# A change to a kernel

A Trainium2 kernel in raw Bass. Each change is traced through the code before it is run; then its result is given, and at the end why.

## The inputs

From the reference program:

~~~python
D_MODEL = 2048
BATCH = 1
SEQ = 256
DEPTH = 2
N_MIXERS = 2
N_HEADS = 16
HEAD_DIM = D_MODEL // N_HEADS
DSA_KV_HEADS = 4
DSA_GROUP = N_HEADS // DSA_KV_HEADS
IDX_HEADS = 16
IDX_DIM = 128
TOPK_MAX = 256
Q_BLOCK = 128
D_FF = 5632
CONV_WIDTH = 3
ROPE_THETA = 10000.0
NORM_EPS = 1e-6
N_A_LAYERS = (DEPTH + 1) // 2
N_B_LAYERS = DEPTH // 2
DSA_Q_COLS = N_HEADS * HEAD_DIM
DSA_KV_COLS = DSA_KV_HEADS * HEAD_DIM
DSA_QI_COLS = IDX_HEADS * IDX_DIM
DSA_KI_COLS = IDX_DIM
DSA_WI_COLS = IDX_HEADS
DSA_IN_COLS = DSA_Q_COLS + 2 * DSA_KV_COLS + DSA_QI_COLS + DSA_KI_COLS + DSA_WI_COLS
kernel_name = "hybrid_stickbreaking_dsa_convffn"
_drawn_inputs = setup_inputs
def setup_inputs(seed: int = 0) -> dict:
    key = jax.random.key(seed)
    ks = jax.random.split(key, 16)
    f32 = jnp.float32
    def nrm(k, shape, fan_in):
        return jax.random.normal(k, shape, f32) * (fan_in ** -0.5)
    def gain(k, shape):
        return 1.0 + 0.02 * jax.random.normal(k, shape, f32)
    return {
        "x": jax.random.normal(ks[0], (BATCH, SEQ, D_MODEL), f32),
        "attn_norm_g": gain(ks[1], (DEPTH, D_MODEL)),
        "ffn_norm_g": gain(ks[2], (DEPTH, D_MODEL)),
        "sb_w_qkv": nrm(ks[3], (N_A_LAYERS, D_MODEL, 3 * N_HEADS * HEAD_DIM), D_MODEL),
        "sb_w_o": nrm(ks[4], (N_A_LAYERS, N_HEADS * HEAD_DIM, D_MODEL), N_HEADS * HEAD_DIM),
        "dsa_w_in": nrm(ks[5], (N_B_LAYERS, D_MODEL, DSA_IN_COLS), D_MODEL),
        "dsa_q_norm_g": gain(ks[6], (N_B_LAYERS, HEAD_DIM)),
        "dsa_k_norm_g": gain(ks[7], (N_B_LAYERS, HEAD_DIM)),
        "dsa_ik_norm_g": gain(ks[8], (N_B_LAYERS, IDX_DIM)),
        "dsa_w_o": nrm(ks[9], (N_B_LAYERS, N_HEADS * HEAD_DIM, D_MODEL), N_HEADS * HEAD_DIM),
        "ffn_w_up": nrm(ks[10], (DEPTH, D_MODEL, 2 * D_FF), D_MODEL),
        "ffn_conv_w": nrm(ks[11], (DEPTH, CONV_WIDTH, 2 * D_FF), CONV_WIDTH),
        "ffn_conv_b": 0.01 * jax.random.normal(ks[12], (DEPTH, 2 * D_FF), f32),
        "ffn_w_down": nrm(ks[13], (DEPTH, D_FF, D_MODEL), D_FF),
    }
def setup_inputs(seed=0):
    import zlib
    import numpy as np
    out = dict(_drawn_inputs(seed))
    spreads = {}
    factors = {'dsa_q_norm_g': 8.0, 'dsa_k_norm_g': 8.0, 'dsa_ik_norm_g': 3.512, 'ffn_conv_b': 3.808}
    for name, (base, spread) in spreads.items():
        noise = np.random.default_rng([zlib.crc32(name.encode()), seed]).standard_normal(out[name].shape)
        drawn = base * np.exp(spread * noise) if base else spread * noise
        out[name] = __import__('jax').numpy.asarray(drawn.astype(out[name].dtype))
    for name, factor in factors.items():
        out[name] = (out[name] * factor).astype(out[name].dtype)
    return out
~~~

## The kernel

This version passes the check below. Parts that the changes do not touch are left out, as marked.

~~~python
from contextlib import ExitStack
import numpy as np
import concourse.bass as bass
from concourse import mybir
F32 = mybir.dt.float32
F32R = mybir.dt.float32r
ALU = mybir.AluOpType
ACT = mybir.ActivationFunctionType
AX = mybir.AxisListType
P = 128
D = 2048
T = 256
KT = D // P
FF = 5632
FT = FF // P
NH = 16
PAIRS = NH // 2
KVH = 4
TOPK = min(256, T // 4)
EPS = 1e-6
ATT_SCALE = float(P) ** -0.5
WI_SCALE = float(P) ** -0.5 * float(NH) ** -0.5
BIG = 1e30
PIECE = 1024
RING = 4
QKV0 = PAIRS * 12
WO = 4 * 8
# ... lines 28 to 36 stand in the diff
V_CONV = 4 * KT
V_DSA = V_CONV + 2 * UPG * 32
NV = V_DSA + 3
C_TRI, C_ONE, C_AVG, C_ID, C_SBM, C_CM, C_COS, C_SIN = 0, 128, 256, 384, 512, 640, 1024, 1280
NC = 1536
def build(nc, x_in, w_all, vecs_in, consts_in, out):
    with ExitStack() as ctx:
# ... lines 44 to 47 left out
        psum = ctx.enter_context(nc.psum_tensor("psum", [P, 8, 512], F32))
# ... lines 49 to 52 left out
        xg = sb("xg", [P, KT, 2 * T], F32R)
        vecs = sb("vecs", [P, NV + 1])
        avg_d = sb("avg_d", [P, P])
        rs = sb("rs", [P, T + 2])
# ... lines 57 to 65 left out
        idr = sb("idr", [P, P], F32R, att_ctx)
# ... lines 67 to 78 left out
        v_all = sb("v_all", [P, 2, 512], F32, l1)
        v_cur = sb("v_cur", [P, 2, P], F32, l1)
        k_all = sb("k_all", [P, KVH, T], F32, l1)
        ki = sb("ki", [P, T], F32, l1)
        tu = sb("tu", [P, 2, T], F32, l1)
        usq = sb("usq", [P, 2, T], F32, l1)
        rsn = sb("rsn", [P, 2, T], F32, l1)
        ra = sb("ra", [P, 2, T], F32, l1)
        rb = sb("rb", [P, 2, T], F32, l1)
        qr = sb("qr", [P, 2, T], F32, l1)
        rl = sb("rl", [P, 2, 384], F32, l1)
        score = sb("score", [P, 384], F32, l1)
        work = sb("work", [P, 384], F32, l1)
        cum = sb("cum", [P, 384], F32, l1)
        ones = sb("ones", [P, 256], F32, l1)
# ... lines 94 to 102 left out
        rope_c = sb("rope_c", [P, 3, T], F32, l1)
        rope_s = sb("rope_s", [P, 3, T], F32, l1)
        wi_t = sb("wi_t", [P, T], F32, l1)
        wi_s = sb("wi_s", [P, 2, NH], F32, l1)
        rcs = sb("rcs", [P, 2], F32, l1)
        raw_full = [sem(f"raw_full{s}") for s in range(RING)]
        hi_ready, lo_ready, piece_used = sem("hi_ready"), sem("lo_ready"), sem("piece_used")
        gains_in, vecs_in_s, avg_in, cst_in = sem("gains_loaded"), sem("vecs_loaded"), sem("avg_loaded"), sem("cst_loaded")
        x_loaded = [sem(f"x_loaded{g}") for g in range(4)]
        stored, pads_zero, ones_set = sem("stored"), sem("pads_zero"), sem("ones_set")
        acc_free, b_copied = sem("acc_free"), sem("b_copied")
        x_ready, sq_ready, sqsum_ready = sem("x_ready"), sem("sq_ready"), sem("sqsum_ready")
        xhi_ready, xg_ready = sem("xhi_ready"), sem("xg_ready")
        stat_ready, root_ready, rs_ready = sem("stat_ready"), sem("root_ready"), sem("rs_ready")
        rsq_ready, id_ready = sem("rsq_ready"), sem("id_ready")
# ... lines 118 to 125 left out
        v1_ready, vcur_ready = sem("v1_ready"), sem("vcur_ready")
        tables_ready = sem("tables_ready")
        wi_copied, wi_sum, wi_turned, rcs_s, wis_ready = (sem(n) for n in ("wi_copied", "wi_sum", "wi_turned", "rcs_s", "wis_ready"))
        rb_copied, rb_sum, rb_u, rb_sq = sem("rb_copied"), sem("rb_sum"), sem("rb_u"), sem("rb_sq")
        ms_ready, ln_ready, rsn_ready = sem("ms_ready"), sem("ln_ready"), sem("rsn_ready")
        terms, roped, qr_ready = sem("terms"), sem("roped"), sem("qr_ready")
        lg_ready, rl_ready, sc_half, sc_ready = sem("lg_ready"), sem("rl_ready"), sem("sc_half"), sem("sc_ready")
# ... lines 133 to 137 left out
        avg_h, ident = cst[:, C_AVG:C_AVG + P], cst[:, C_ID:C_ID + P]
        cmask = cst[:, C_CM:C_CM + 384]
        cos_t, sin_t = cst[:, C_COS:C_COS + T], cst[:, C_SIN:C_SIN + T]
# ... lines 141 to 168 left out
        def _(act):
            def split(c, i=None, per=0):
                if c >= NPIECES:
                    return
                act.wait_ge(raw_full[c % RING], times(i, 16 * per // RING) + 16 * (c // RING + 1))
                if c >= RING or i is not None:
                    act.wait_ge(piece_used, times(i, per) + c - RING + 1)
                act.copy(w_hi[:, c % RING, :], raw[:, c % RING, :]).then_inc(hi_ready, 1)
            def norm(m, g):
# ... lines 178 to 180 left out
                else:
                    act.wait_ge(x_ready, n - 4 + 1)
                for k in range(4):
                    act.activation(xg[:, 4 * g + k, 0:T], xres[:, 4 * g + k, :], ACT.Copy, scale=gain(m, 4 * g + k)).then_inc(xhi_ready, 1)
                if m == 0:
                    split(g)
                if not (m == 0 and g == 0):
                    act.wait_ge(sqsum_ready, n)
                act.activation(conv[:, :, :], xres[:, 4 * g:4 * g + 4, :], ACT.Square).then_inc(sq_ready, 1)
            def root(m, bank):
                act.wait_ge(stat_ready, m + 1)
# ... lines 192 to 204 stand in the diff
                            norm(m, g - 1)
                    copy_b(4 * (m - 1) + g, 4 * (g % 2), base + g * per + per - 1)
            eps_ap = vecs[:, NV:NV + 1]
            act.dma_start(vecs[:, 0:V_CONV], vecs_in[:, 0:V_CONV]).then_inc(gains_in, 16)
# ... lines 209 to 212 left out
            act.dma_start(vecs[:, V_CONV:], vecs_in[:, V_CONV:]).then_inc(vecs_in_s, 16)
            act.dma_start(cst[:, :], consts_in[:, 0:NC]).then_inc(cst_in, 16)
# ... lines 215 to 217 left out
            def l0_ab(j):
                act.wait_ge(la_ready, j + 1)
                if not isinstance(j, int) or j > 0:
                    act.wait_ge(o_ready, j)
                act.activation(aw[:, :, :], psum[:, 5:7, 0:384], ACT.Exp).then_inc(a_ready, 1)
            def l0_out(j):
                act.wait_ge(o_ready, j + 1)
# ... lines 225 to 231 stand in the diff
                    if e == 2 and first:
                        root(0, 7)
                        act.preload_act_table_set("natural_log_exp_and_others")
                    if e == 2 and not first:
                        l0_out(j - 1)
                    if e == 3:
                        act.wait_ge(piece_used, n0 + 4)
                        if not first:
                            act.wait_ge(q_ready, j)
                        act.copy(tq[:, :, :], psum[:, 0:2, T:2 * T]).then_inc(qb_copied, 1)
                    if e == 7:
                        act.wait_ge(piece_used, n0 + 8)
                        if not first:
                            act.wait_ge(k_ready, j)
                        act.copy(tk[:, :, :], psum[:, 2:4, T:2 * T]).then_inc(kb_copied, 1)
# ... lines 247 to 277 left out
            def up_slot(layer, i, e, base):
# ... lines 279 to 284 left out
                if e in (8, 16):
                    act.wait_ge(up_scaled, u + 1)
                    for k in range(4):
                        last = act.activation(conv[:, k, :], upad[:, k, 0:T], ACT.Identity,
                                              scale=conv_scalars(layer, i, val, k, 0), bias=conv_scalars(layer, i, val, k, 3))
# ... lines 290 to 296 left out
            def mlp_layer(layer):
                base = BASE_WO[layer] + WO
# ... lines 299 to 308 left out
                with act.Fori(0, UPG) as i:
                    for e in range(7, 23):
                        split(base + e + RING, i, 16)
                        up_slot(layer, i, e, base)
# ... lines 313 to 333 stand in the diff
                    act.wait_ge(qr_ready, B)
                act.copy(tu[:, 0:nh, :], psum[:, bank0:bank0 + nh, T:2 * T]).then_inc(rb_copied, 1)
                if nb is not None:
                    act.wait_ge(rb_u, nb + 1)
                    act.activation(usq[:, 0:nh, :], tu[:, 0:nh, :], ACT.Square).then_inc(rb_sq, 1)
            def norm_scale(nh, nb):
                act.wait_ge(ms_ready, nb + 1)
                act.activation(rsn[:, 0:nh, :], psum[:, 5, 0:nh * T].rearrange("p (h t) -> p h t", h=nh), ACT.Ln, bias=eps_ap).then_inc(ln_ready, 1)
                act.wait_ge(ln_ready, nb + 1)
                act.activation(rsn[:, 0:nh, :], rsn[:, 0:nh, :], ACT.Exp, scale=-0.5).then_inc(rsn_ready, 1)
            def relu(t):
                act.wait_ge(lg_ready, t + 1)
                act.wait_ge(sc_ready, t + 1)
                act.activation(rl[:, :, :], psum[:, 6:8, 0:384], ACT.Relu).then_inc(rl_ready, 1)
            def exps(t):
                act.wait_ge(nm_ready, t + 1)
                for h in range(2):
                    for th in range(2):
                        c = slice(at[th], at[th] + width[th])
                        last = act.activation(pr[:, h, c], psum[:, 6 + h, c], ACT.Exp, bias=nmx[:, th, h:h + 1], scale=ATT_SCALE,
                                              accum_out=sums[:, th, h:h + 1])
                last.then_inc(p_ready, 1)
            def prt_copy(t):
                act.wait_ge(tr_ready, t + 1)
                act.copy(prt[:, :, :], psum[:, 6:8, 0:384]).then_inc(pt_ready, 1)
            def out_hi(t):
                act.wait_ge(av_ready, t + 1)
# ... lines 361 to 384 stand in the diff
                        prt_copy(t_soft)
                    if e == 3:
# ... lines 387 to 420 stand in the diff
            def split(c, i=None, per=0):
                if c >= NPIECES:
                    return
                dve.wait_ge(hi_ready, times(i, per) + c + 1)
                dve.tensor_tensor(w_lo[:, c % RING, :], raw[:, c % RING, :], f32(w_hi[:, c % RING, :]), ALU.subtract).then_inc(lo_ready, 1)
            def norm(m, g):
# ... lines 427 to 431 left out
                last.then_inc(xg_ready, 1)
# ... lines 433 to 435 left out
                dve.tensor_reduce(gates[:, g, :], conv[:, :, :].rearrange("p k t -> p t k"), AX.X, ALU.add).then_inc(sqsum_ready, 1)
            def recip(m):
                dve.wait_ge(root_ready, m + 1)
                dve.reciprocal(rs[:, :], rs[:, :]).then_inc(rs_ready, 1)
            def add_group(o, g, bank0):
                dve.wait_ge(b_copied, o + 1)
# ... lines 442 to 450 stand in the diff
                        if g and e == 1 and m < 4:
                            norm(m, g - 1)
                    add_group(4 * (m - 1) + g, g, 4 * (g % 2))
# ... lines 454 to 457 left out
            def l0_out(j):
                dve.wait_ge(att_hi, j + 1)
                dst = att[:, bass.ds(2 * j, 2), :]
                dve.tensor_tensor(dst[:, :, T:2 * T], psum[:, 7, :].rearrange("p (h t) -> p h t", h=2), f32(dst[:, :, 0:T]),
                                  ALU.subtract).then_inc(att_ready, 1)
            def over_heads(ap, n=2):
                return ap.unsqueeze(1).to_broadcast([P, n, T])
# ... lines 465 to 499 left out
            def up_slot(layer, i, e):
# ... lines 501 to 519 left out
                if e == 20:
                    dve.wait_ge(h_hi, f + 1)
                    dst = hid[:, bass.ds(4 * i, 4), :]
                    dve.tensor_tensor(dst[:, :, T:2 * T], gates[:, :, :], f32(dst[:, :, 0:T]), ALU.subtract).then_inc(h_ready, 1)
            def mlp_layer(layer):
                base = BASE_WO[layer] + WO
# ... lines 526 to 529 left out
                for e in range(7):
# ... lines 531 to 533 left out
                    if e == 4:
                        recip(m)
                        dve.wait_ge(rs_ready, m + 1)
                with dve.Fori(0, UPG) as i:
                    for e in range(7, 23):
                        split(base + e + RING, i, 16)
# ... lines 540 to 604 stand in the diff
                        c = slice(at[th], at[th] + width[th])
                        last = dve.scalar_tensor_tensor(out=score[:, c], in0=rl[:, h, c], scalar=wi_s[:, th, bass.ds(2 * t + h, 1)],
                                                        in1=score[:, c], op0=ALU.mult, op1=ALU.add)
                    last.then_inc(sc_ready if h else sc_half, 1)
# ... lines 609 to 613 left out
            def mask_scores():
                dve.wait_ge(sc_ready, PAIRS + 1)
                link(dve.tensor_tensor(score[:, :], score[:, :], cmask, ALU.add))
                link(dve.tensor_copy(work[:, :], score[:, :]))
            def top_rounds(th, lo, hi):
                w = work[:, at[th]:at[th] + width[th]]
                for r in range(lo, hi):
                    link(dve.max(top8[:, th, :], w))
                    if r < TOPK // 8 - 1:
                        link(dve.match_replace(w, top8[:, th, :], w, -3e38))
            def select(th):
# ... lines 625 to 636 left out
            def maxes(t):
                dve.wait_ge(s_ready, t + 1)
                for th in range(2):
                    last = dve.tensor_reduce(mx[:, th, :], psum[:, 6:8, at[th]:at[th] + width[th]], AX.X, ALU.max)
                last.then_inc(mx_ready, 1)
                dve.wait_ge(mx_ready, t + 1)
                dve.tensor_scalar(nmx[:, :, :], mx[:, :, :], -ATT_SCALE, None, ALU.mult).then_inc(nm_ready, 1)
            def normalise(t):
                dve.wait_ge(p_ready, t + 1)
                dve.reciprocal(rc[:, :, :], sums[:, :, :]).then_inc(rc_ready, 1)
                dve.wait_ge(rc_ready, t + 1)
                for h in range(2):
                    for th in range(2):
                        c = slice(at[th], at[th] + width[th])
                        last = dve.tensor_scalar(pr[:, h, c], pr[:, h, c], rc[:, th, h:h + 1], None, ALU.mult)
                last.then_inc(pn_ready, 1)
            def out_lo(t):
                dve.wait_ge(att_hi, PAIRS + t + 1)
# ... lines 655 to 668 stand in the diff
                for th in range(2):
# ... lines 670 to 686 stand in the diff
                        if t_av is not None:
# ... lines 688 to 735 stand in the diff
            def mm(o, lhsT, rhs, start=False):
                return pe.matmul(o, lhsT, rhs, start=start, stop=True, skip_group_check=True)
            def proj(c, i, per, bank0, act_in, kts, k0_, cols, first):
                pe.wait_ge(lo_ready, times(i, per) + c + 1)
                s = c % RING
                for ct in range(cols // P):
                    for kk in range(kts):
                        w = slice(kk * cols + ct * P, kk * cols + (ct + 1) * P)
                        k = k0_ + kk
                        mm(psum[:, bank0 + ct, :], w_hi[:, s, w], act_in[:, k, :], first and kk == 0)
                        last = mm(psum[:, bank0 + ct, 0:T], w_lo[:, s, w], act_in[:, k, 0:T])
                last.then_inc(piece_used, 1)
            def proj_tokens(c, i, per, places, kts, k0_, cols, first):
                pe.wait_ge(lo_ready, times(i, per) + c + 1)
# ... lines 750 to 760 left out
            def stat(m, bank):
                pe.wait_ge(sqsum_ready, 4 * (m + 1))
                if m == 0:
                    pe.wait_ge(avg_in, 16)
                for g in range(4):
                    mm(psum[:, bank, 0:T], avg_d[:, :], gates[:, g, :], g == 0)
                for th in range(2):
                    for g in range(4):
                        last = mm(psum[:, bank, T + th:T + th + 1], gates[:, g, th * P:(th + 1) * P], avg_d[:, 0:1])
                last.then_inc(stat_ready, 1)
            def out_groups(base, layer, per, src, n0, ready, tail=None):
# ... lines 772 to 810 left out
            def l0_pair(j, i, per, first):
                c0 = 0 if i is not None else 12 * j
                for e in range(12):
                    kind, q = e // 4, e % 4
# ... lines 815 to 845 left out
            def up_body(layer, i, fi, base, m):
                for e in range(16):
                    if e % 8 == 0:
                        pe.wait_ge(acc_free, GROUPS * layer + 3 + 2 * i + e // 8)
                    if m is not None and e < 8 and e % 2 == 0:
                        pe.wait_ge(xg_ready, 4 * m + e // 2 + 1)
# ... lines 852 to 854 left out
                    if m is not None and e == 4:
                        pe.wait_ge(acc_free, GROUPS * layer + 4)
                        stat(m, 4)
            def mlp_layer(layer):
                base = BASE_WO[layer] + WO
                up_body(layer, 0, None, base, 1 + 2 * layer)
                with pe.Fori(1, UPG) as i:
                    up_body(layer, i, i, base, None)
# ... lines 863 to 882 stand in the diff
                    pe.wait_ge(rsn_ready, nb)
                mm(psum[:, 5, 0:nh * T], avg_h, usq[:, 0:nh, :], True).then_inc(ms_ready, 1)
            def turn_wi():
                pe.wait_ge(wi_sum, 1)
                for th in range(2):
                    last = pe.transpose(psum[:, 4, th * P:(th + 1) * P], wi_t[:, th * P:(th + 1) * P], ident)
                last.then_inc(wi_turned, 1)
            def logits(t):
                pe.wait_ge(qr_ready, t + 2)
                if not (isinstance(t, int) and t == 0):
                    pe.wait_ge(rl_ready, t)
                for h in range(2):
                    mm(psum[:, 6 + h, 0:P], qr[:, h, 0:P], ki[:, 0:P], True)
                    last = mm(psum[:, 6 + h, P:384], qr[:, h, P:T], ki[:, :])
                last.then_inc(lg_ready, 1)
# ... lines 898 to 910 left out
            def transposes(t):
                pe.wait_ge(pn_ready, t + 1)
                for h in range(2):
                    for o, c in ((0, 0), (1, 1), (2, 2)):
                        last = pe.transpose(psum[:, 6 + h, o * P:(o + 1) * P], pr[:, h, c * P:(c + 1) * P], ident)
                last.then_inc(tr_ready, 1)
            def values(t, n_v):
                pe.wait_ge(pt_ready, t + 1)
                pe.wait_ge(vcur_ready, n_v)
                pe.wait_ge(att_ready, PAIRS + t)
                o = psum[:, 4, :].rearrange("p (h t) -> p h t", h=2)
# ... lines 922 to 938 stand in the diff
                    if e == 3:
                        if t_log is not None:
                            logits(t_log)
                        if t_tr is not None:
# ... lines 943 to 970 stand in the diff
                    pe.wait_ge(rb_sum, 19)
                pe.wait_ge(att_ready, PAIRS + e + 1)
            out_groups(BASE_WO[1], 1, 8, att, 0, wo1_ready, l1_tail)
            mlp_layer(1)
def _pieces(w, kts, cols):
    k, n = w.shape
    return w.reshape(k // (P * kts), kts, P, n // cols, cols).transpose(3, 0, 2, 1, 4).reshape(n // cols, k // (P * kts), P, PIECE)
# ... lines 978 to 994 left out
def kernel(x, attn_norm_g, ffn_norm_g, sb_w_qkv, sb_w_o, dsa_w_in, dsa_q_norm_g, dsa_k_norm_g, dsa_ik_norm_g, dsa_w_o,
# ... lines 996 to 1001 left out
    flat = lambda *p: [q.reshape(-1, P, PIECE) for q in p]
    qkv = [_pieces(a["qkv"][0][:, n * D:(n + 1) * D], 4, 256) for n in range(3)]
    win = a["win"][0]
    kv = KVH * P
    q, k, v, qi, kk, wi = np.split(win, np.cumsum([D, kv, kv, D, P]), axis=1)
    def mlp(layer):
# ... lines 1008 to 1016 stand in the diff
    taps = np.concatenate([a["cw"], a["cb"][:, None]], axis=1)
    taps = taps.reshape(2, 4, 2, UPG, 4, P).transpose(5, 0, 3, 2, 4, 1).reshape(P, -1)
    dsa = [a[n][0] for n in ("qg", "kg", "ig")]
    vecs = np.concatenate(gains + [taps, np.stack(dsa, axis=1), np.full((P, 1), EPS, np.float32)], axis=1)
# ... lines 1021 to 1034 left out
~~~

## The check

Each version is built for the chip and then run in the instruction-level simulator with its race detector on. The run must end, and the outputs must be finite and agree with the reference within bounds. A version can fail by a data race, a semaphore race, a deadlock, NaN or inf, wrong values, a read of memory that it has not written, or a refusal by the build. The simulator fills memory that was never written with NaN and refuses most reads of bytes that still belong to an earlier tile.

## Change 1, to the kernel above

~~~diff
--- before.py
+++ after.py
@@ -28,9 +28,14 @@
 UPG = FF // 512
 UP = UPG * 16
 DN = 4 * (FT // 2)
-L1V, L1KI, L1QI, L1K, L1Q = 8, 4, PAIRS * 4, 8, PAIRS * 4
-BASE_WO = (QKV0, QKV0 + WO + UP + DN + L1V + L1KI + L1QI + L1K + L1Q)
 BASE_L1 = QKV0 + WO + UP + DN
+L1_QI0 = BASE_L1
+L1_KI = L1_QI0 + 4
+L1_QI = L1_KI + 4
+L1_V = L1_QI + 4 * (PAIRS - 1)
+L1_K = L1_V + 8
+L1_Q = L1_K + 8
+BASE_WO = (QKV0, L1_Q + 4 * PAIRS)
 NPIECES = BASE_WO[1] + WO + UP + DN
 GROUPS = 4 + 2 * UPG + 4
 V_GAIN = 0
@@ -192,13 +197,15 @@
                 act.activation(rs[:, :], psum[:, bank, 0:T + 2], ACT.Sqrt, bias=eps_ap).then_inc(root_ready, 1)
             def copy_b(group, bank0, last_piece):
                 act.wait_ge(piece_used, last_piece + 1)
-                act.wait_ge(x_ready, group) if group else None
+                if group:
+                    act.wait_ge(x_ready, group)
                 act.copy(part[:, :, :], psum[:, bank0:bank0 + 4, T:2 * T]).then_inc(b_copied, 1)
-            def out_groups(base, per, m, e0=0, tail=None):
+            def out_groups(base, per, m, e0=0, tail=None, head=None):
                 for g in range(4):
                     for e in range(e0 if g == 0 else 0, per):
-                        c = base + g * per + e
-                        split(c + RING)
+                        if head and g == 0:
+                            head(e)
+                        split(base + g * per + e + RING)
                         if tail and g == 0:
                             tail(e)
                         if g and e == 0 and m < 4:
@@ -225,7 +232,7 @@
                 act.copy(att[:, bass.ds(2 * j, 2), 0:T], psum[:, 7, :].rearrange("p (h t) -> p h t", h=2)).then_inc(att_hi, 1)
             def l0_pair(j, i, per, first):
                 for e in range(12):
-                    split((0 if i is not None else 0) + e + RING + (0 if i is not None else 12 * j), i, per)
+                    split((0 if i is not None else 12 * j) + e + RING, i, per)
                     n0 = 12 * j
                     if e == 0 and not first:
                         l0_ab(j - 1)
@@ -313,21 +320,6 @@
                 out_groups(base + UP, FT // 2, 2 + 2 * layer, 7)
             mlp_layer(0)
             act.dma_start(cst[:, :], consts_in[:, 0:NC]).then_inc(cst_in, 16)
-            for e in range(8):
-                split(BASE_L1 + e + RING)
-                if e == 0:
-                    norm(2, 3)
-                    act.wait_ge(cst_in, 32)
-                    act.copy(idr[:, :], ident).then_inc(id_ready, 1)
-                if e == 4:
-                    root(2, 4)
-                    act.preload_act_table_set("natural_log_exp_and_others")
-                if e == 7:
-                    act.wait_ge(piece_used, BASE_L1 + 8)
-                    act.wait_ge(rs_ready, 3)
-                    for st in range(2):
-                        last = act.activation(v_all[:, st, :], psum[:, st, :], ACT.Copy, scale=rs[:, T + st:T + st + 1])
-                    last.then_inc(v1_ready, 1)
             def evac(B, bank0, nh, last_piece, nb):
                 act.wait_ge(piece_used, last_piece + 1)
                 if not (isinstance(B, int) and B == 0):
@@ -361,24 +353,31 @@
                 act.copy(att[:, bass.ds(2 * t, 2), 0:T], psum[:, 4, :].rearrange("p (h t) -> p h t", h=2)).then_inc(att_hi, 1)
             def set_v(g):
                 act.copy(v_cur[:, :, :], v_all[:, :, bass.ds(g * P, P)]).then_inc(vcur_ready, 1)
-            kbase = BASE_L1 + L1V
-            for e in range(2):
-                split(kbase + e + RING)
-            evac(0, 2, 1, kbase + 1, 0)
-            for e in range(2, 4):
-                split(kbase + e + RING)
-            act.wait_ge(piece_used, kbase + 4)
+            for e in range(4):
+                split(L1_QI0 + e + RING)
+                if e == 0:
+                    norm(2, 3)
+                    act.wait_ge(cst_in, 32)
+                    act.copy(idr[:, :], ident).then_inc(id_ready, 1)
+            evac(0, 0, 2, L1_QI0 + 3, None)
+            for e in range(4):
+                split(L1_KI + e + RING)
+                if e == 0:
+                    root(2, 4)
+                    act.preload_act_table_set("natural_log_exp_and_others")
+                if e == 1:
+                    evac(1, 2, 1, L1_KI + 1, 0)
+            act.wait_ge(piece_used, L1_KI + 4)
             act.copy(wi_t[:, :], psum[:, 3, T:2 * T]).then_inc(wi_copied, 1)
-            qibase = kbase + L1KI
             def block1(B, i, per, par, nb, prev_norm, t_relu, t_soft, t_av, base, v_g=None):
                 for e in range(4):
-                    split(base + e + RING, i, per)
-                    if e == 0 and t_relu is not None:
-                        relu(t_relu)
                     if e == 0 and v_g is not None:
                         set_v(v_g)
                     if e == 0 and t_soft is not None:
                         exps(t_soft)
+                    if e == 0 and t_relu is not None:
+                        relu(t_relu)
+                    split(base + e + RING, i, per)
                     if e == 1 and prev_norm is not None:
                         norm_scale(prev_norm[1], prev_norm[0])
                     if e == 2 and t_soft is not None:
@@ -387,34 +386,42 @@
                         evac(B, 2 * par, 2, base + times(i, per) + 3, nb)
                         if t_av is not None:
                             out_hi(t_av)
-            block1(1, None, 0, 0, None, (0, 1), None, None, None, qibase)
-            block1(2, None, 0, 1, None, None, None, None, None, qibase + 4)
+            block1(2, None, 0, 0, None, (0, 1), None, None, None, L1_QI)
             with act.Fori(0, 3) as i:
-                block1(3 + 2 * i, i, 8, 0, None, None, 2 * i, None, None, qibase + 8)
-                block1(4 + 2 * i, i, 8, 1, None, None, 2 * i + 1, None, None, qibase + 12)
-            block1(9, None, 0, 0, 1, None, 6, None, None, qibase + 32)
-            block1(10, None, 0, 1, 2, (1, 2), 7, None, None, qibase + 36)
-            block1(11, None, 0, 0, 3, (2, 2), None, None, None, qibase + 40)
-            block1(12, None, 0, 1, 4, (3, 2), None, None, None, qibase + 44)
+                block1(3 + 2 * i, i, 8, 1, None, None, 2 * i, None, None, L1_QI + 4)
+                block1(4 + 2 * i, i, 8, 0, None, None, 2 * i + 1, None, None, L1_QI + 8)
+            for e in range(8):
+                if e % 4 == 0:
+                    relu(6 + e // 4)
+                split(L1_V + e + RING)
+            act.wait_ge(piece_used, L1_V + 8)
+            for st in range(2):
+                last = act.activation(v_all[:, st, :], psum[:, 2 + st, :], ACT.Copy, scale=rs[:, T + st:T + st + 1])
+            last.then_inc(v1_ready, 1)
+            block1(9, None, 0, 0, 1, None, None, None, None, L1_K)
+            block1(10, None, 0, 1, 2, (1, 2), None, None, None, L1_K + 4)
+            block1(11, None, 0, 0, 3, (2, 2), None, None, None, L1_Q)
+            block1(12, None, 0, 1, 4, (3, 2), None, None, None, L1_Q + 4)
             with act.Fori(0, 3) as i:
-                block1(13 + 2 * i, i, 8, 0, 5 + 2 * i, (4 + 2 * i, 2), None, 2 * i, 2 * i, qibase + 48, v_g=i)
-                block1(14 + 2 * i, i, 8, 1, 6 + 2 * i, (5 + 2 * i, 2), None, 2 * i + 1, 2 * i + 1, qibase + 52)
-            def l1_tail(e):
+                block1(13 + 2 * i, i, 8, 0, 5 + 2 * i, (4 + 2 * i, 2), None, 2 * i, 2 * i, L1_Q + 8, v_g=i)
+                block1(14 + 2 * i, i, 8, 1, 6 + 2 * i, (5 + 2 * i, 2), None, 2 * i + 1, 2 * i + 1, L1_Q + 12)
+            def l1_head(e):
                 if e == 0:
                     set_v(3)
                     exps(6)
+                if e == 3:
+                    exps(7)
+            def l1_tail(e):
                 if e == 1:
                     norm_scale(2, 10)
+                    prt_copy(6)
                 if e == 2:
-                    prt_copy(6)
-                if e == 3:
                     out_hi(6)
                 if e == 4:
-                    exps(7)
-                if e == 6:
                     prt_copy(7)
+                if e == 5:
                     out_hi(7)
-            out_groups(BASE_WO[1], 8, 3, 0, l1_tail)
+            out_groups(BASE_WO[1], 8, 3, 0, l1_tail, l1_head)
             mlp_layer(1)
         @block.vector
         def _(dve):
@@ -442,9 +449,11 @@
                 dve.tensor_tensor(part[:, :, :], psum[:, bank0:bank0 + 4, 0:T], part[:, :, :], ALU.add).then_inc(acc_free, 1)
                 dve.wait_ge(acc_free, GROUPS * (o // 8) + (4 + 2 * UPG) * (o // 4 % 2) + g + 1)
                 dve.tensor_tensor(xres[:, 4 * g:4 * g + 4, :], xres[:, 4 * g:4 * g + 4, :], part[:, :, :], ALU.add).then_inc(x_ready, 1)
-            def out_groups(base, per, m, e0=0, tail=None):
+            def out_groups(base, per, m, e0=0, tail=None, head=None):
                 for g in range(4):
                     for e in range(e0 if g == 0 else 0, per):
+                        if head and g == 0:
+                            head(e)
                         split(base + g * per + e + RING)
                         if tail and g == 0:
                             tail(e)
@@ -540,65 +549,48 @@
                         up_slot(layer, i, e)
                 out_groups(base + UP, FT // 2, 2 + 2 * layer, 7)
             mlp_layer(0)
-            for e in range(8):
-                split(BASE_L1 + e + RING)
-                if e == 1:
-                    norm(2, 3)
-                if e == 2:
-                    dve.wait_ge(cst_in, 32)
-                    for n in range(3):
-                        dve.tensor_scalar(rope_c[:, n, :], cos_t, vecs[:, V_DSA + n:V_DSA + n + 1], None, ALU.mult)
-                        last = dve.tensor_scalar(rope_s[:, n, :], sin_t, vecs[:, V_DSA + n:V_DSA + n + 1], None, ALU.mult)
-                    last.then_inc(tables_ready, 1)
-                    dve.memset(score[:, :], 0.0).then_inc(sc_ready, 1)
-                    dve.memset(ones[:, :], 1.0).then_inc(ones_set, 1)
-                    dve.wait_ge(ones_set, 1)
-                    dve.wait_ge(tables_ready, 1)
-                if e == 4:
-                    recip(2)
-                    dve.wait_ge(rs_ready, 3)
-                    dve.tensor_scalar(rcs[:, :], rs[:, T:T + 2], WI_SCALE, None, ALU.mult).then_inc(rcs_s, 1)
             def evac(B, bank0, nh, nb):
                 dve.wait_ge(rb_copied, B + 1)
                 dve.tensor_tensor(tu[:, 0:nh, :], psum[:, bank0:bank0 + nh, 0:T], tu[:, 0:nh, :], ALU.add).then_inc(rb_sum, 1)
                 if nb is not None:
                     dve.wait_ge(rb_sum, B + 1)
                     dve.tensor_tensor(tu[:, 0:nh, :], tu[:, 0:nh, :], over_heads(rs[:, 0:T], nh), ALU.mult).then_inc(rb_u, 1)
-            def rope(B, nh, nb, c_t, s_t, dst, after=None):
-                if nb is None:
-                    dve.wait_ge(rb_sum, B + 1)
-                else:
-                    dve.wait_ge(rb_u, nb + 1)
-                dve.tensor_tensor(ra[:, 0:nh, :], tu[:, 0:nh, :], over_heads(c_t, nh), ALU.mult)
-                for lo, hi in ((0, P // 2), (P // 2, 0)):
-                    last = dve.tensor_tensor(rb[hi:hi + P // 2, 0:nh, :], tu[lo:lo + P // 2, 0:nh, :],
-                                             s_t[lo:lo + P // 2, :].unsqueeze(1).to_broadcast([P // 2, nh, T]), ALU.mult)
-                last.then_inc(terms, 1)
-                dve.wait_ge(terms, B + 1)
-                if after is not None:
-                    dve.wait_ge(*after)
-                if nb is None:
-                    dve.tensor_tensor(dst, ra[:, 0:nh, :], rb[:, 0:nh, :], ALU.add).then_inc(qr_ready, 1)
-                else:
-                    dve.tensor_tensor(ra[:, 0:nh, :], ra[:, 0:nh, :], rb[:, 0:nh, :], ALU.add).then_inc(roped, 1)
-                    dve.wait_ge(roped, nb + 1)
-                    dve.wait_ge(rsn_ready, nb + 1)
-                    dve.tensor_tensor(dst, ra[:, 0:nh, :], rsn[:, 0:nh, :], ALU.mult).then_inc(qr_ready, 1)
-            def rope_prev(B, kind, nb=None):
+            def rope(B, nh, nb, c_t, s_t, dst, after=None, parts=(0, 1)):
+                if 0 in parts:
+                    if nb is None:
+                        dve.wait_ge(rb_sum, B + 1)
+                    else:
+                        dve.wait_ge(rb_u, nb + 1)
+                    dve.tensor_tensor(ra[:, 0:nh, :], tu[:, 0:nh, :], over_heads(c_t, nh), ALU.mult)
+                    for lo, hi in ((0, P // 2), (P // 2, 0)):
+                        last = dve.tensor_tensor(rb[hi:hi + P // 2, 0:nh, :], tu[lo:lo + P // 2, 0:nh, :],
+                                                 s_t[lo:lo + P // 2, :].unsqueeze(1).to_broadcast([P // 2, nh, T]), ALU.mult)
+                    last.then_inc(terms, 1)
+                    dve.wait_ge(terms, B + 1)
+                    if nb is not None:
+                        dve.tensor_tensor(ra[:, 0:nh, :], ra[:, 0:nh, :], rb[:, 0:nh, :], ALU.add).then_inc(roped, 1)
+                if 1 in parts:
+                    if after is not None:
+                        dve.wait_ge(*after)
+                    if nb is None:
+                        dve.tensor_tensor(dst, ra[:, 0:nh, :], rb[:, 0:nh, :], ALU.add).then_inc(qr_ready, 1)
+                    else:
+                        dve.wait_ge(roped, nb + 1)
+                        dve.wait_ge(rsn_ready, nb + 1)
+                        dve.tensor_tensor(dst, ra[:, 0:nh, :], rsn[:, 0:nh, :], ALU.mult).then_inc(qr_ready, 1)
+            def rope_prev(B, kind, nb=None, parts=(0, 1)):
                 if kind == "ki":
                     rope(B, 1, nb, rope_c[:, 2, :], rope_s[:, 2, :], ki[:, :].unsqueeze(1))
                 elif kind == "qi":
-                    first = isinstance(B, int) and B == 1
+                    first = isinstance(B, int) and B == 0
                     rope(B, 2, None, cos_t, sin_t, qr[:, :, :], None if first else (lg_ready, B - 1))
                 elif kind == "k":
                     rope(B, 2, nb, rope_c[:, 1, :], rope_s[:, 1, :], k_all[:, 2 * (B - 9):2 * (B - 9) + 2, :])
                 else:
                     after = (lg_ready, 8) if isinstance(B, int) and B == 11 else (s_ready, B - 11)
-                    rope(B, 2, nb, rope_c[:, 0, :], rope_s[:, 0, :], qr[:, :, :], after)
+                    rope(B, 2, nb, rope_c[:, 0, :], rope_s[:, 0, :], qr[:, :, :], after, parts)
             def add_scores(t):
                 dve.wait_ge(rl_ready, t + 1)
-                if isinstance(t, int) and t == 0:
-                    dve.wait_ge(wis_ready, 1)
                 for h in range(2):
                     dve.wait_ge(sc_half if h else sc_ready, t + 1)
                     for th in range(2):
@@ -655,14 +647,6 @@
                 dst = att[:, bass.ds(2 * t, 2), :]
                 dve.tensor_tensor(dst[:, :, T:2 * T], psum[:, 4, :].rearrange("p (h t) -> p h t", h=2), f32(dst[:, :, 0:T]),
                                   ALU.subtract).then_inc(att_ready, 1)
-            kbase = BASE_L1 + L1V
-            for e in range(2):
-                split(kbase + e + RING)
-            evac(0, 2, 1, 0)
-            for e in range(2, 4):
-                split(kbase + e + RING)
-            dve.wait_ge(wi_copied, 1)
-            dve.tensor_tensor(wi_t[:, :], psum[:, 3, 0:T], wi_t[:, :], ALU.add).then_inc(wi_sum, 1)
             def index_weights():
                 dve.wait_ge(wi_turned, 1)
                 dve.wait_ge(rcs_s, 1)
@@ -670,17 +654,42 @@
                     last = dve.tensor_scalar(wi_s[:, th, :], psum[:, 4, th * P:th * P + NH], rs[:, T + th:T + th + 1], rcs[:, th:th + 1],
                                              ALU.mult, ALU.mult)
                 last.then_inc(wis_ready, 1)
-            qibase = kbase + L1KI
+                dve.wait_ge(wis_ready, 1)
+            for e in range(4):
+                split(L1_QI0 + e + RING)
+                if e == 1:
+                    norm(2, 3)
+                if e == 2:
+                    dve.wait_ge(cst_in, 32)
+                    for n in range(3):
+                        dve.tensor_scalar(rope_c[:, n, :], cos_t, vecs[:, V_DSA + n:V_DSA + n + 1], None, ALU.mult)
+                        last = dve.tensor_scalar(rope_s[:, n, :], sin_t, vecs[:, V_DSA + n:V_DSA + n + 1], None, ALU.mult)
+                    last.then_inc(tables_ready, 1)
+                    dve.memset(score[:, :], 0.0).then_inc(sc_ready, 1)
+                    dve.memset(ones[:, :], 1.0).then_inc(ones_set, 1)
+                    dve.wait_ge(ones_set, 1)
+                    dve.wait_ge(tables_ready, 1)
+            evac(0, 0, 2, None)
+            for e in range(4):
+                split(L1_KI + e + RING)
+                if e == 0:
+                    recip(2)
+                    dve.wait_ge(rs_ready, 3)
+                    dve.tensor_scalar(rcs[:, :], rs[:, T:T + 2], WI_SCALE, None, ALU.mult).then_inc(rcs_s, 1)
+                    rope_prev(0, "qi")
+                if e == 1:
+                    evac(1, 2, 1, 0)
+            dve.wait_ge(wi_copied, 1)
+            dve.tensor_tensor(wi_t[:, :], psum[:, 3, 0:T], wi_t[:, :], ALU.add).then_inc(wi_sum, 1)
             def block1(B, i, per, par, nb, prev, t_score, t_soft, t_av, base, extra=None):
                 for e in range(4):
+                    if e == 0 and t_soft is not None:
+                        maxes(t_soft)
+                        normalise(t_soft)
                     split(base + e + RING, i, per)
                     if e == 0 and t_score is not None:
                         add_scores(t_score)
-                    if e == 0 and t_soft is not None:
-                        maxes(t_soft)
-                    if e == 1 and t_soft is not None:
-                        normalise(t_soft)
-                    if e == 1:
+                    if e == 1 and prev is not None:
                         rope_prev(B - 1, *prev)
                     if e == 3:
                         evac(B, 2 * par, 2, nb)
@@ -688,48 +697,52 @@
                             out_lo(t_av)
                     if extra is not None:
                         extra(e)
+            block1(2, None, 0, 0, None, ("ki", 0), None, None, None, L1_QI, lambda e: index_weights() if e == 2 else None)
+            with dve.Fori(0, 3) as i:
+                block1(3 + 2 * i, i, 8, 1, None, ("qi",), 2 * i, None, None, L1_QI + 4)
+                block1(4 + 2 * i, i, 8, 0, None, ("qi",), 2 * i + 1, None, None, L1_QI + 8)
+            for e in range(8):
+                split(L1_V + e + RING)
+                if e % 4 == 0:
+                    add_scores(6 + e // 4)
+                if e == 1:
+                    rope_prev(8, "qi")
+                if e == 4:
+                    mask_scores()
+                if e >= 5:
+                    top_rounds(1, 2 * (e - 5), 2 * (e - 4))
             def topk_a(e):
                 if e == 0:
-                    mask_scores()
+                    top_rounds(1, 6, 8)
                 if e == 2:
-                    top_rounds(1, 0, 4)
+                    top_rounds(0, 0, 4)
             def topk_b(e):
                 if e == 0:
-                    top_rounds(1, 4, 8)
+                    top_rounds(0, 4, 8)
                 if e == 2:
-                    top_rounds(0, 0, 8)
+                    select(0)
             def topk_c(e):
                 if e == 0:
-                    select(0)
+                    select(1)
+            block1(9, None, 0, 0, 1, None, None, None, None, L1_K, topk_a)
+            block1(10, None, 0, 1, 2, ("k", 1), None, None, None, L1_K + 4, topk_b)
+            block1(11, None, 0, 0, 3, ("k", 2), None, None, None, L1_Q, topk_c)
+            block1(12, None, 0, 1, 4, ("q", 3), None, None, None, L1_Q + 4)
+            with dve.Fori(0, 3) as i:
+                block1(13 + 2 * i, i, 8, 0, 5 + 2 * i, ("q", 4 + 2 * i), None, 2 * i, 2 * i, L1_Q + 8)
+                block1(14 + 2 * i, i, 8, 1, 6 + 2 * i, ("q", 5 + 2 * i), None, 2 * i + 1, 2 * i + 1, L1_Q + 12)
+            def l1_head(e):
+                if e in (0, 3):
+                    maxes(6 + e // 3)
+                    normalise(6 + e // 3)
+            def l1_tail(e):
+                if e in (0, 1):
+                    rope_prev(18, "q", 10, (e,))
                 if e == 2:
-                    select(1)
-            block1(1, None, 0, 0, None, ("ki", 0), None, None, None, qibase, lambda e: index_weights() if e == 2 else None)
-            block1(2, None, 0, 1, None, ("qi",), None, None, None, qibase + 4)
-            with dve.Fori(0, 3) as i:
-                block1(3 + 2 * i, i, 8, 0, None, ("qi",), 2 * i, None, None, qibase + 8)
-                block1(4 + 2 * i, i, 8, 1, None, ("qi",), 2 * i + 1, None, None, qibase + 12)
-            block1(9, None, 0, 0, 1, ("qi",), 6, None, None, qibase + 32)
-            block1(10, None, 0, 1, 2, ("k", 1), 7, None, None, qibase + 36, topk_a)
-            block1(11, None, 0, 0, 3, ("k", 2), None, None, None, qibase + 40, topk_b)
-            block1(12, None, 0, 1, 4, ("q", 3), None, None, None, qibase + 44, topk_c)
-            with dve.Fori(0, 3) as i:
-                block1(13 + 2 * i, i, 8, 0, 5 + 2 * i, ("q", 4 + 2 * i), None, 2 * i, 2 * i, qibase + 48)
-                block1(14 + 2 * i, i, 8, 1, 6 + 2 * i, ("q", 5 + 2 * i), None, 2 * i + 1, 2 * i + 1, qibase + 52)
-            def l1_tail(e):
-                if e == 0:
-                    maxes(6)
-                if e == 1:
-                    normalise(6)
-                    rope_prev(18, "q", 10)
-                if e == 3:
                     out_lo(6)
-                if e == 4:
-                    maxes(7)
                 if e == 5:
-                    normalise(7)
-                if e == 6:
                     out_lo(7)
-            out_groups(BASE_WO[1], 8, 3, 0, l1_tail)
+            out_groups(BASE_WO[1], 8, 3, 0, l1_tail, l1_head)
             mlp_layer(1)
         @block.tensor
         def _(pe):
@@ -863,20 +876,6 @@
                 out_groups(base + UP, layer, FT // 2, hid, 4 + 2 * UPG,
                            lambda e: pe.wait_ge(h_ready, UPG * layer + e // 2 + 1))
             mlp_layer(0)
-            pe.wait_ge(acc_free, GROUPS - 1)
-            for e in range(8):
-                if e % 2 == 0:
-                    pe.wait_ge(xg_ready, 8 + e // 2 + 1)
-                proj_tokens(BASE_L1 + e, None, 0, ((psum[:, 0, :], True), (psum[:, 1, :], True)), 2, 2 * e, 512, e == 0)
-                if e == 4:
-                    pe.wait_ge(acc_free, GROUPS)
-                    stat(2, 4)
-            kbase = BASE_L1 + L1V
-            for e in range(2):
-                proj(kbase + e, None, 0, 2, xg, 8, 8 * e, P, e == 0)
-            for e in range(2):
-                proj(kbase + 2 + e, None, 0, 3, xg, 8, 8 * e, P, e == 0)
-            qibase = kbase + L1KI
             def mean_squares(nh, nb):
                 pe.wait_ge(rb_sq, nb + 1)
                 if not (isinstance(nb, int) and nb == 0):
@@ -922,17 +921,17 @@
                 mm(o, v_cur[:, 0, :], prt[:, :, 0:T], True)
                 mm(o[:, :, P:T], v_cur[:, 1, :], prt[:, :, T:384]).then_inc(av_ready, 1)
             def block1(B, i, per, par, prev_nh, prev_nb, t_log, t_score, g_score, t_tr, n_v, base):
-                if isinstance(B, int) and B == 1:
+                if isinstance(B, int) and B == 9:
+                    pe.wait_ge(rb_sum, 9)
+                elif isinstance(B, int) and B == 10:
                     pe.wait_ge(v1_ready, 1)
-                elif isinstance(B, int) and B == 2:
-                    pe.wait_ge(wi_sum, 1)
                 else:
                     pe.wait_ge(rb_sum, B - 1)
                 for e in range(4):
                     proj(base + e, i, per, 2 * par, xg, 4, 4 * e, 256, e == 0)
                     if e == 1 and prev_nb is not None:
                         mean_squares(prev_nh, prev_nb)
-                    if e == 1 and isinstance(B, int) and B == 1:
+                    if e == 1 and isinstance(B, int) and B == 2:
                         turn_wi()
                     if e == 2 and t_tr is not None:
                         transposes(t_tr)
@@ -943,28 +942,42 @@
                             values(t_tr, n_v)
                         if t_score is not None:
                             scores(t_score, g_score)
-            block1(1, None, 0, 0, 1, 0, None, None, None, None, None, qibase)
-            block1(2, None, 0, 1, 2, None, 0, None, None, None, None, qibase + 4)
+            pe.wait_ge(acc_free, GROUPS - 1)
+            for e in range(4):
+                pe.wait_ge(xg_ready, 8 + e + 1)
+                proj(L1_QI0 + e, None, 0, 0, xg, 4, 4 * e, 256, e == 0)
+            for e in range(4):
+                proj(L1_KI + e, None, 0, 2 + e // 2, xg, 8, 8 * (e % 2), P, e % 2 == 0)
+                if e == 0:
+                    pe.wait_ge(acc_free, GROUPS)
+                    stat(2, 4)
+            block1(2, None, 0, 0, 1, 0, 0, None, None, None, None, L1_QI)
             with pe.Fori(0, 3) as i:
-                block1(3 + 2 * i, i, 8, 0, 2, None, 2 * i + 1, None, None, None, None, qibase + 8)
-                block1(4 + 2 * i, i, 8, 1, 2, None, 2 * i + 2, None, None, None, None, qibase + 12)
-            block1(9, None, 0, 0, 2, None, 7, None, None, None, None, qibase + 32)
-            block1(10, None, 0, 1, 2, 1, None, None, None, None, None, qibase + 36)
-            block1(11, None, 0, 0, 2, 2, None, None, None, None, None, qibase + 40)
-            block1(12, None, 0, 1, 2, 3, None, 0, 0, None, None, qibase + 44)
+                block1(3 + 2 * i, i, 8, 1, 2, None, 2 * i + 1, None, None, None, None, L1_QI + 4)
+                block1(4 + 2 * i, i, 8, 0, 2, None, 2 * i + 2, None, None, None, None, L1_QI + 8)
+            pe.wait_ge(wi_sum, 1)
+            pe.wait_ge(rb_sum, 8)
+            for e in range(8):
+                proj_tokens(L1_V + e, None, 0, ((psum[:, 2, :], True), (psum[:, 3, :], True)), 2, 2 * e, 512, e == 0)
+                if e == 3:
+                    logits(7)
+            block1(9, None, 0, 0, 2, None, None, None, None, None, None, L1_K)
+            block1(10, None, 0, 1, 2, 1, None, None, None, None, None, L1_K + 4)
+            block1(11, None, 0, 0, 2, 2, None, None, None, None, None, L1_Q)
+            block1(12, None, 0, 1, 2, 3, None, 0, 0, None, None, L1_Q + 4)
             with pe.Fori(0, 3) as i:
-                block1(13 + 2 * i, i, 8, 0, 2, 4 + 2 * i, None, 2 * i + 1, i, 2 * i, i + 1, qibase + 48)
-                block1(14 + 2 * i, i, 8, 1, 2, 5 + 2 * i, None, 2 * i + 2, i + 1, 2 * i + 1, i + 1, qibase + 52)
+                block1(13 + 2 * i, i, 8, 0, 2, 4 + 2 * i, None, 2 * i + 1, i, 2 * i, i + 1, L1_Q + 8)
+                block1(14 + 2 * i, i, 8, 1, 2, 5 + 2 * i, None, 2 * i + 2, i + 1, 2 * i + 1, i + 1, L1_Q + 12)
             def l1_tail(e):
                 if e == 1:
                     mean_squares(2, 10)
+                    transposes(6)
                 if e == 2:
-                    transposes(6)
-                if e == 3:
                     values(6, 4)
                     scores(7, 3)
-                if e == 6:
+                if e == 4:
                     transposes(7)
+                if e == 5:
                     values(7, 4)
             def wo1_ready(e):
                 if e == 0:
@@ -1008,9 +1021,11 @@
         up = a["up"][layer]
         both = np.concatenate([_pieces(up[:, :FF], 2, 512), _pieces(up[:, FF:], 2, 512)], axis=1)
         return flat(both, _pieces(a["dn"][layer], 2, 512))
+    qip = _pieces(qi, 4, 256)
     w_all = np.concatenate(
         flat(np.concatenate(qkv, axis=1), _pieces(a["wo0"][0], 2, 512)) + mlp(0)
-        + flat(_pieces(v, 2, 512), _pieces(kk, 8, P), _pieces(np.pad(wi, ((0, 0), (0, P - NH))), 8, P), _pieces(qi, 4, 256), _pieces(k, 4, 256), _pieces(q, 4, 256),
+        + flat(qip[:1], _pieces(kk, 8, P), _pieces(np.pad(wi, ((0, 0), (0, P - NH))), 8, P), qip[1:],
+               _pieces(v, 2, 512), _pieces(k, 4, 256), _pieces(q, 4, 256),
                _pieces(a["wo1"][0], 2, 512)) + mlp(1))
     assert w_all.shape == (NPIECES, P, PIECE)
     gains = [g.reshape(KT, P).T for g in (a["ag"][0], a["fg"][0], a["ag"][1], a["fg"][1])]
~~~

### Trace

1. Hunks in order.
 - Constants: layer 1 piece order becomes qi0 (4), ki+wi (4), qi (28), v (8), k (8), q (32).
 - ScalarE `copy_b`, `l0_pair`: respelling only. `out_groups` gains `head`, called before `split`.
 - ScalarE layer 1: the v prologue goes; evac(0) is now qi pair 0 (banks 0,1), evac(1) is ki (bank 2), wi bank 3; v moves to banks 2,3 after block 8; `relu`, `exps` precede `split`; the tail is repacked.
 - VectorE: the same order; `rope` is cut into parts; top-k starts inside the v pieces; `wait_ge(wis_ready, 1)` moves into `index_weights`.
 - TensorE: same order, new bank guards, `logits(7)` inside v.
 - Host: `qip[:1]`, kk, wi, `qip[1:]`, v, k, q.

2. Piece numbers. `_pieces(qi, 4, 256)` has 8 column groups of 4 pieces, so `qip[:1]` is 4 and `qip[1:]` 28. kk and wi give 2 each, v 8, k 8, q 32. The code: L1_KI = L1_QI0+4, L1_QI = +8, L1_V = L1_QI+28, L1_K = +8, L1_Q = +8, `BASE_WO[1]` = L1_Q+32. The loop `L1_QI + 4` and `+ 8` with per 8 for i = 0, 1, 2 covers L1_QI+4..+27; block 2 takes +0..+3. The totals and contents match, and the sum 84 + wo is unchanged (8+4+32+8+32).

3. Start of layer 1. TensorE waits `acc_free, GROUPS - 1` (banks 0-3 free), then `xg_ready` 9, 10, 11, 12 for qi0 pieces of 4 k-tiles each. Could the last wait hang? ScalarE calls `norm(2, 3)` at e = 0, VectorE at e = 1 after a split that needs `piece_used` L1_QI0+2 through ScalarE. TensorE reaches that with xg_ready 10, already given in the down projection. No cycle. `stat(2, 4)` follows ki piece 0 behind `acc_free, GROUPS`.

4. evac(0), evac(1) and `tu`. ScalarE copies banks 0,1 into tu after L1_QI0+4 pieces; VectorE adds, rb_sum = 1. At L1_KI e = 0 VectorE does `recip(2)`, waits rs_ready 3, then `rope_prev(0, "qi")`: rb_sum 1, terms 1, `qr_ready` 1. ScalarE evac(1) waits `qr_ready` 1 before overwriting tu. It reaches this after `root(2, 4)`, which VectorE's recip needs, so neither blocks the other. tu is now written earlier than before; whether it shares bytes with something stat still reads lies in left-out allocation lines and cannot be decided here.

5. Removed `act.wait_ge(rs_ready, 3)` before the v copy, scale `rs[:, T + st...]`. Is rs ordered? VectorE waits rs_ready 3 before rope(0), whose increment makes qr_ready 1, and ScalarE waits that in evac(1). The reciprocal has landed long before v.

6. ki, wi and bank 4. Block 2 on TensorE: `mean_squares(1, 0)` needs rb_sq 1, given by evac(1). `turn_wi` writes bank 4, which root read; it waits wi_sum, which VectorE issues after recip waited root_ready 3. `index_weights` at e = 2 of block 2 waits wi_turned, then wis_ready; `add_scores(0)` comes in block 3. The dropped conditional wait is covered on the same engine.

7. Bank reuse by hand.
 - Block 2, banks 0,1: waits rb_sum 1, which is evac(0).
 - Block 3, banks 2,3: rb_sum 2 is evac(1), and wi_sum was waited in `turn_wi`.
 - Block 4, banks 0,1: rb_sum 3 is evac(2). Block 8: rb_sum 7 is evac(6).
 - v, banks 2,3: `rb_sum, 8` is evac(7). Block 9, banks 0,1: `rb_sum, 9` is evac(8).
 - Block 10, banks 2,3: `v1_ready`. Block 11: rb_sum 10. Block 12: rb_sum 11.
 Every occupant is drained first, and the PSUM page's rule on one bank and two engines holds.

8. Indexer counts. `logits(t)` waits qr_ready t+2. qr_ready after ropes 0 and 1 is 2, so logits(0) has both qi0 and ki. Pair t ≥ 1 is rope(t+1), count t+2. Rope(2) waits lg_ready 1 before overwriting qr, rope(8) waits 7. TensorE issues logits(0) in block 2, 1..6 in blocks 3..8, and 7 after v piece 3. Trip i = 0: relu(0) needs lg_ready 1 and sc_ready 1 (the memset). Trip i = 2: relu(5) in block 8 needs logits(5) from block 7.

9. Does `relu` before `split` starve TensorE? At v e = 4 ScalarE waits lg_ready 8. logits(7) stands after piece L1_V+3; that piece was split in block 8, and it needs qr_ready 9 from VectorE at v e = 1 and rl_ready 7 from ScalarE at e = 0. sc_ready 8 comes from `add_scores(6)` at e = 0. All precede. Pieces L1_V+4..7 were split at e = 0..3.

10. Top-k. add_scores(7) at e = 4 gives sc_ready 9, then mask_scores waits exactly 9. For th 1 the rounds are 0-2, 2-4, 4-6, then 6-8; for th 0, 0-4 and 4-8: eight each, TOPK // 8 = 8. select(0) and select(1) follow both and precede block 12's scores(0). The body of `select` is left out; its order is unchanged.

11. Cut rope. Part 0 writes ra, rb, increments terms, waits it, adds into ra with roped. Part 1 waits roped before the multiply, as the VectorE page demands of a read after write on one engine. With nb None, the terms wait still precedes the add. roped counts: ki 1, k 2 and 3, q from 4; nb+1 each time.

12. Softmax trips. VectorE runs maxes(t), normalise(t) before its split; ScalarE runs exps(t) before its split. maxes waits s_ready, exps nm_ready, normalise p_ready: a straight chain. For block 13, scores(0) was issued in block 12 with rope(11) done there, and TensorE's four pieces of block 13 are already split. pr is rewritten only after prt_copy waited tr_ready; sums after the earlier reciprocal, through nm_ready.

13. Output projection, W = BASE_WO[1]. e = 0: softmax 6, rope(18) part 0. e = 1: TensorE mean_squares(10) and transposes(6); ScalarE norm_scale then prt_copy(6); VectorE part 1 makes qr_ready 19. e = 2: values(6), scores(7). e = 3: softmax 7 needs s_ready 8, given at e = 2 with W+2 split long before. e = 4: transposes(7); W+4 was split at e = 0. e = 5: values(7) waits att_ready 15 from out_lo(6) at e = 2; out_lo(7) gives 16. Piece 7 waits `PAIRS + e + 1` = 16. No later wait sits ahead of its producer. prt is rewritten after out_hi(6) waited av_ready 7.

14. Weighing. No fault was found in counts, banks, buffers or waits. The riskiest new access is the v copy reading rs without its own wait, closed by `act.wait_ge(qr_ready, B)` in evac(1), behind VectorE's `dve.wait_ge(rs_ready, 3)`. What remains is unseen: the allocation behind tu, and `scores` and `select`. The forecast is a pass.

Verdict before the run: it passes the check (chance of passing: 87 in 100).

### Result

The version passed the check.

## Why change 1 passed

A near version failed with a data race:

~~~text
RaceCondition: Single-core race (core 0)
READ(wi_s) without proper synchronization with prior op WRITE(wi_s) which is DVE instruction #800, but this READ is only synchronized with DVE instructions through #798.
Prior Instruction I-2883 : DVE TensorScalarPtr wait:S[rcs_s]>=1 out=[dt.float32@wi_s_set:[[32, 128], [1, 16]]] in=[dt.float32@psum_set+2048:[[4096, 128], [1, 16]], dt.float32@rs_set+256:[[258, 128], [1, 1]], dt.float32@rcs_set:[[2, 128], [1, 1]]] op0=AluOpType.mult reverse0=False op1=AluOpType.mult reverse1=False apply_transpose=False is_tensor_scalar_addr=False is_scalar_tensor_tensor=False is_tensor_tensor_scan=False negate_second_output=False 
[cut]
~~~

From that version to this one:

~~~diff
--- before.py
+++ after.py
@@ -592,6 +592,4 @@
             def add_scores(t):
                 dve.wait_ge(rl_ready, t + 1)
-                if isinstance(t, int) and t == 0:
-                    dve.wait_ge(wis_ready, 1)
                 for h in range(2):
                     dve.wait_ge(sc_half if h else sc_ready, t + 1)
@@ -657,4 +655,5 @@
                                              ALU.mult, ALU.mult)
                 last.then_inc(wis_ready, 1)
+                dve.wait_ge(wis_ready, 1)
             for e in range(4):
                 split(L1_QI0 + e + RING)
~~~

The weak place is `wi_s` on VectorE. `index_weights` writes it in block 2 at e == 2, and `add_scores` first reads it in block 3 at e == 0. The Trainium skill's VectorE page says that the DRAIN does not make a same-engine read-after-write safe; the message holds the code to that rule, although the page also measured that one intervening DVE op removes the stale read, and several stand between here.

In the near version the only wait was guarded by `if isinstance(t, int) and t == 0`. The first call comes from `with dve.Fori(0, 3) as i` with t = `2 * i`, no Python int, and the later calls pass 6 and 7, so the wait was never emitted. Between write and read, `evac(2, ...)` has nb None and waits only for ScalarE's `rb_copied`. The message matches: the write is `DVE instruction #800`, the read is ordered `through #798`. The first reader in `add_scores` is the likely partner, since the read's own instruction is not shown.

The passing version puts `dve.wait_ge(wis_ready, 1)` straight after the increment in `index_weights`, so every later reader is covered.

The older kernel had the same dead guard. There `index_weights` ran in block 1, and `rope_prev(1, "qi")` in block 2 waited `rb_sum` 2, which comes from evac(1), issued after the `wi_s` writes.

On a chip. No chip run of this version is shown, and a pass in the simulator leaves that open.

The trace in hindsight. The forecast was right. Step 6 decided it: `index_weights` waits `wis_ready` itself before `add_scores(0)` in block 3. It did not say that the removed guard could never fire under `Fori`, and step 14 ranked the v copy's read of `rs` as riskier. Recounted and matching: 84 layer pieces, `rb_sum` 8 before v, `qr_ready` 9 for logits(7), `sc_ready` 9 for `mask_scores`, `att_ready` 16 for the last piece. Step 4's doubt about bytes shared with `tu` rested on left-out allocation lines, and steps 10 and 14 left `select` and `scores` unseen; the pass settles these for the simulator only.

To carry over. When blocks are reordered around a `Fori`, check whether a wait guarded by `isinstance(t, int)` is emitted at all, and whether a same-engine read was ordered only by an unrelated wait that the new order puts after it.
